# A change to a kernel

A Trainium2 kernel in raw Bass. Each change is traced through the code before it is run; then its result is given, and at the end why.

## The inputs

From the reference program:

~~~python
D_MODEL = 1024
BATCH = 1
SEQ = 1024
DEPTH = 2
CHUNK = 64
D_MIX = D_MODEL
M_HEADS = 4
M_HEAD_DIM = 128
M_WIDTH = M_HEADS * M_HEAD_DIM
CONV_K = 4
A_HEADS = 8
A_KV_HEADS = 2
A_HEAD_DIM = 64
A_WIDTH = A_HEADS * A_HEAD_DIM
A_KV_WIDTH = A_KV_HEADS * A_HEAD_DIM
WINDOW = 128
WIN_CHUNKS = WINDOW // CHUNK
ROPE_THETA = 10000.0
D_FF = 4 * D_MODEL
EPS = 1e-6
SPLIT_SIZES = (M_WIDTH, M_WIDTH, M_WIDTH, M_HEADS, M_HEADS, M_WIDTH, A_WIDTH, A_KV_WIDTH, A_KV_WIDTH)
P_IN = sum(SPLIT_SIZES)
kernel_name = 'hymba_mlstm_swa_block'
_drawn_inputs = setup_inputs
def setup_inputs(seed: int = 0) -> dict:
    key = jax.random.key(seed)
    ks = jax.random.split(key, 16)
    f32 = jnp.float32
    x = jax.random.normal(ks[0], (BATCH, SEQ, D_MODEL), f32)
    norm1_g = 1.0 + 0.02 * jax.random.normal(ks[1], (DEPTH, D_MODEL), f32)
    w_in = jax.random.normal(ks[2], (DEPTH, D_MODEL, P_IN), f32) * D_MODEL ** -0.5
    conv_w = jax.random.normal(ks[3], (DEPTH, CONV_K, 2 * M_WIDTH), f32) * CONV_K ** -0.5
    conv_b = 0.02 * jax.random.normal(ks[4], (DEPTH, 2 * M_WIDTH), f32)
    i_bias = 0.1 * jax.random.normal(ks[5], (DEPTH, M_HEADS), f32)
    f_bias = jnp.broadcast_to(jnp.linspace(3.0, 6.0, M_HEADS, dtype=f32), (DEPTH, M_HEADS)) + 0.1 * jax.random.normal(ks[6], (DEPTH, M_HEADS), f32)
    gate_b = jnp.concatenate([i_bias, f_bias], axis=-1)
    mlstm_norm_g = 1.0 + 0.02 * jax.random.normal(ks[7], (DEPTH, M_WIDTH), f32)
    q_norm_g = 1.0 + 0.02 * jax.random.normal(ks[8], (DEPTH, A_HEAD_DIM), f32)
    k_norm_g = 1.0 + 0.02 * jax.random.normal(ks[9], (DEPTH, A_HEAD_DIM), f32)
    sinks = 0.5 * jax.random.normal(ks[10], (DEPTH, A_HEADS), f32)
    w_out = jax.random.normal(ks[11], (DEPTH, D_MIX, D_MODEL), f32) * D_MIX ** -0.5
    norm2_g = 1.0 + 0.02 * jax.random.normal(ks[12], (DEPTH, D_MODEL), f32)
    w_ff1 = jax.random.normal(ks[13], (DEPTH, D_MODEL, D_FF), f32) * D_MODEL ** -0.5
    w_ff2 = jax.random.normal(ks[14], (DEPTH, D_FF, D_MODEL), f32) * D_FF ** -0.5
    return {'x': x, 'norm1_g': norm1_g, 'w_in': w_in, 'conv_w': conv_w, 'conv_b': conv_b,
            'gate_b': gate_b, 'mlstm_norm_g': mlstm_norm_g, 'q_norm_g': q_norm_g, 'k_norm_g': k_norm_g,
            'sinks': sinks, 'w_out': w_out, 'norm2_g': norm2_g, 'w_ff1': w_ff1, 'w_ff2': w_ff2}
def setup_inputs(seed=0):
    import zlib
    import numpy as np
    out = dict(_drawn_inputs(seed))
    spreads = {}
    factors = {'norm1_g': 3.334,
     'conv_b': 6.906,
     'mlstm_norm_g': 5.852,
     'q_norm_g': 8.0,
     'k_norm_g': 8.0,
     'sinks': 8.0}
    for name, (base, spread) in spreads.items():
        noise = np.random.default_rng([zlib.crc32(name.encode()), seed]).standard_normal(out[name].shape)
        drawn = base * np.exp(spread * noise) if base else spread * noise
        out[name] = __import__('jax').numpy.asarray(drawn.astype(out[name].dtype))
    for name, factor in factors.items():
        out[name] = (out[name] * factor).astype(out[name].dtype)
    return out
~~~

## The kernel

This version passes the check below. Parts that the changes do not touch are left out, as marked.

~~~python
import math
from contextlib import ExitStack
import concourse.bass as bass
from concourse import mybir
F32 = mybir.dt.float32
F32R = mybir.dt.float32r
BF16 = mybir.dt.bfloat16
ALU = mybir.AluOpType
ACT = mybir.ActivationFunctionType
AX = mybir.AxisListType
P = 128
D = 1024
S = 1024
DEPTH = 2
NT = S // P
# ... lines 16 to 20 left out
CH = FF // 256
# ... lines 22 to 31 left out
RING = 4
def trunk_kernel(nc, x, wtoken, wstream, rows, norm_g, cols, rope, consts, selector, out):
    LN_KAPPA = math.log(4.0 * math.sqrt(P))
    es = ExitStack()
    with es:
        def sem(name):
            return es.enter_context(nc.semaphore(name))
# ... lines 39 to 66 left out
        raw = [ring_r(f"raw{s}", [P, 4 * GW], F32) for s in range(RING)]
# ... lines 68 to 73 left out
        whi = [br(f"whi{s}", [P, D], F32R) for s in range(RING)]
        br = Region(ahi1_at)
        wlo = [br(f"wlo{s}", [P, D], F32R) for s in range(RING)]
# ... lines 77 to 199 left out
        ps = es.enter_context(nc.psum_tensor("ps", [P, 8, 512], F32))
# ... lines 201 to 213 left out
        s_raw = [sem(f"s_raw{s}") for s in range(RING)]
        w_hi, w_lo, w_more = sem("w_hi"), sem("w_lo"), sem("w_more")
        s_half, s_mult = sem("s_half"), sem("s_mult")
        n_ss, n_v, n_rs, n_y, n_tr, n_hi, n_lo = [sem(f"n_{n}") for n in ("ss", "v", "rs", "y", "tr", "hi", "lo")]
        s_spill = sem("s_spill")
        a_gN, a_ln, a_logf = [sem(f"a_{n}") for n in ("gN", "ln", "logf")]
        a_b, a_bN, a_aN, a_row, a_rz, a_max = [sem(f"a_{n}") for n in ("b", "bN", "aN", "row", "rz", "max")]
# ... lines 221 to 227 left out
        b_one = sem("b_one")
        b_qkt, b_qS, b_kp, b_sc, b_max = [sem(f"b_{n}") for n in ("qkt", "qS", "kp", "sc", "max")]
        b_p, b_es, b_pt, b_pa, b_pd, b_pv, b_den, b_rd, b_ctx, b_ct, b_at = [
            sem(f"b_{n}") for n in ("p", "es", "pt", "pa", "pd", "pv", "den", "rd", "ctx", "ct", "at")]
        b_ao = [sem(f"b_ao{b}") for b in range(2)]
        b_go = [sem(f"b_go{b}") for b in range(2)]
        b_g, b_ev, b_tap, b_cv, b_th, b_si, b_gs, b_pad = [
            sem(f"b_{n}") for n in ("g", "ev", "tap", "cv", "th", "si", "gs", "pad")]
# ... lines 236 to 242 stand in the diff
            sem(f"c_{n}") for n in ("num", "kv", "up", "den", "sq", "rs", "hn")]
        c_ht, c_mix, c_mh, c_ml, c_op, c_x, c_ah, c_al = [sem(f"c_{n}") for n in ("ht", "mix", "mh", "ml", "op", "x", "ah", "al")]
        m1_raw = [sem(f"m1_raw{c}") for c in range(2)]
        m1_sum, m1_hi, m1_lo = [sem(f"m1_{n}") for n in ("sum", "hi", "lo")]
        m2_raw, m2_sum, m2_hi, m2_lo = [sem(f"m2_{n}") for n in ("raw", "sum", "hi", "lo")]
        t_sum, t_hi, t_lo = [sem(f"t_{n}") for n in ("sum", "hi", "lo")]
        f_m, f_m1, f_w, f_rel, f_sq, y_m, y_acc = [sem(n) for n in ("f_m", "f_m1", "f_w", "f_rel", "f_sq", "y_m", "y_acc")]
        y_res = sem("y_res")
# ... lines 251 to 268 left out
        LAST = CH // 2 - 1
# ... lines 270 to 281 left out
        def out_raw(k):
            return rx[k - 4][:] if k in (4, 5) else raw[(1 + k if k < 4 else k - 5) % RING][:, 0:D]
        def out_split(eng, l, k):
            if k in (4, 6):
                eng.wait_ge(w_lo, l * U + (UA + UB + RING + {4: 1, 6: 2}[k]))
# ... lines 287 to 292 left out
        def _(sp):
            sp.dma_start(ident[:], consts[0]).then_inc(s_const, 16)
            def unit_a(l, n, slot):
                sp.wait_ge(w_lo, l * U + max(n + 1, RING))
                sp.dma_start(raw[slot][:], wtoken[l, n]).then_inc(s_raw[slot], 16)
            def unit(l, n, slot):
                sp.wait_ge(w_lo, l * U + (n + 1))
                k = n - (UA + UB)
                at = n - UA if k < 0 else UB + ROW[k]
                sp.dma_start(raw[slot][:, 0:D], wstream[l, at]).then_inc(s_raw[slot], 16)
            for l in range(DEPTH):
                def load_par(l):
                    sp.dma_start(rowp[:], rows[l].partition_broadcast(P)).then_inc(s_par, 16)
                    sp.dma_start(pcol[:], cols[l]).then_inc(s_par, 16)
                    sp.dma_start(sel[:], selector).then_inc(s_par, 16)
                if l == 0:
# ... lines 309 to 315 stand in the diff
                    sp.dma_start(tri[:], consts[1]).then_inc(s_mask, 16)
                for n in range(RING, UA):
                    unit_a(l, n, n % RING)
                def load_qk(i, a):
                    sp.dma_start(zq[a][:], zD[i, :, ZA:ZA + 640]).then_inc(b_zq[a], 16)
                    sp.dma_start(ropeT[a][:], rope[i]).then_inc(b_zq[a], 16)
                sp.wait_ge(a_done, l * (3 * NT) + 2 * NT)
                for a in range(2):
                    sp.wait_ge(a_out[a], l * 96 + 3 * 16 + 1)
                    load_qk(a, a)
                for p in range(3):
                    unit(l, UA + p, (2 + p) % RING)
# ... lines 328 to 331 left out
                sp.dma_start(rowD[:, 0].rearrange("t h c -> h t c"), Mneg[:].rearrange("h (t c) -> h t c", c=P)).then_inc(r_st, 16)
                sp.wait_ge(a_eR, l + 1)
                alone(sp)
                sp.dma_start(rowD[:, 1].rearrange("t h c -> h t c"), eRow[:].rearrange("h (t c) -> h t c", c=P)).then_inc(r_st, 16)
# ... lines 336 to 355 left out
                def load_b(j, last):
                    if not last:
# ... lines 358 to 364 left out
                        for k in range(3):
                            s = (2 + k) % RING
                            sp.wait_ge(w_lo, l * U + (j * 3 + k) + (UA + RING + 1))
# ... lines 368 to 372 left out
                    else:
                        for k in range(RING):
                            unit(l, UA + UB + k, (1 + k) % RING)
# ... lines 376 to 401 left out
                sp.wait_ge(r_st, (l + 1) * 32)
# ... lines 403 to 418 left out
                def load_x(i, p, store):
                    sp.wait_ge(c_x, l * (2 * NT) + (i * 2 - 2))
# ... lines 421 to 436 left out
                sp.wait_ge(w_lo, l * U + (UA + UB + RING + 2))
# ... lines 438 to 444 left out
                for t in (NT - 2, NT - 1):
                    sp.wait_ge(c_x, l * (2 * NT) + (t * 2 + 4))
# ... lines 447 to 471 left out
                with sp.Fori(2, LAST) as j:
                    stream_1(j, 0); stream_1(j, 1)
                stream_1(LAST, 0)
# ... lines 475 to 495 left out
                store_ul(LAST, 0)
# ... lines 497 to 510 left out
                store_u(LAST, 1)
# ... lines 512 to 576 left out
        per_layer = [slotA[s] + slotB[s] + slotC[s] for s in range(RING)]
# ... lines 578 to 581 left out
        def unit_raw(n, more=False):
            _, _, c, w = MORE[n // 2] if more else BLOCK[n // 2]
            return raw[n % RING][:].rearrange("p (k c) -> p k c", c=GW)[:, :, c:c + w]
        def unit_in(n, tensors, more=False):
            g, c, _, w = MORE[n // 2] if more else BLOCK[n // 2]
            return tensors[g][:, n % 2 * 4:n % 2 * 4 + 4, c:c + w]
        def ahead(n):
            return {5: (6, 7)}.get(n, ())
        ahi, alo = (ahi0, ahi1, ahi2), (alo0, alo1, alo2)
        @block.scalar
        def _(act):
            def split_a(l, n):
                for m in ahead(n):
                    landed(act, l, m % RING, m // RING, 0)
                    nc.scalar.copy(unit_in(m, ahi, True), unit_raw(m, True))
                landed(act, l, n % RING, n // RING, 0)
                nc.scalar.copy(unit_in(n, ahi), unit_raw(n)).then_inc(w_hi, 1)
            def more_hi(l):
                for m in (2, 3):
                    landed(act, l, m, 0, 0)
                    e = nc.scalar.copy(unit_in(m, ahi, True), unit_raw(m, True))
                e.then_inc(w_more, 1)
            def split_hi(l, slot, before, use, dst):
                landed(act, l, slot, before, use)
                nc.scalar.copy(dst, raw[slot][:, 0:D]).then_inc(w_hi, 1)
            def square(nb, n):
                t = tile_of(nb, n)
                if nb > 0 and nb % 2 == 0:
                    act.wait_ge(y_acc, y_done(nb // 2 - 1, t % 4 // 2))
                else:
                    act.wait_ge(s_x[t], 16)
                act.wait_ge(n_ss, nb * NT + (n + 1))
                nc.scalar.activation(junk[:], xs[:, t, :], ACT.Square, accum_out=ssA[:, n:n + 1]).then_inc(n_ss, 1)
            def norm_hi(nb, n):
                t = tile_of(nb, n)
                act.wait_ge(n_tr, nb * NT + (n + 1 + 2))
# ... lines 618 to 624 stand in the diff
                def evacuate(g, t):
                    b = t % 4
                    q = g * 2 + t // 4
                    act.wait_ge(a_done, l * (3 * NT) + g * NT + (t + 1))
                    act.wait_ge(a_out[b], (l * 96 + q * 16) + 1)
                    if q > 0 and g < 2:
                        act.wait_ge(a_gN, l * NT + (min(g * NT + t, NT + 3) - 3))
                    nc.scalar.copy(zst[b][:, 0:GC[g]], ps[:, G + t % 2, 0:GC[g]]).then_inc(a_ev, 1)
                    act.wait_ge(a_ev, l * (3 * NT) + g * NT + (t + 1 + 2))
                    act.dma_start(zD[tile_of(l * 2, t) if g == 0 else t, :, G0[g]:G0[g] + GC[g]], zst[b][:, 0:GC[g]]).then_inc(a_out[b], 16)
                def square_qk(a, T, n):
                    act.wait_ge(b_zq[a], n * 32 + 32)
                    if a == 0:
                        act.wait_ge(b_rq, T + 1)
                    else:
                        act.wait_ge(b_ss, T)
                    nc.scalar.activation(rc[:], zq[a][:], ACT.Square).then_inc(b_sq, 1)
# ... lines 642 to 652 stand in the diff
                    if 2 <= t < 6:
                        if t == 2 and l > 0:
                            act.wait_ge(y_m, l * YM)
                        split_a(l, t)
                    if t >= 1:
                        evacuate(0, t - 1)
                evacuate(0, NT - 1)
                act.wait_ge(a_gN, (l + 1) * NT)
# ... lines 661 to 682 left out
                def step_b(j, last):
# ... lines 684 to 729 left out
                    def split(k, jj):
                        s = (2 + k) % RING
                        if not (isinstance(jj, int) and jj == 0):
# ... lines 733 to 736 left out
                    if isinstance(j, int) and j == 0:
# ... lines 738 to 758 left out
                def decays(j, p, first):
                    i = j * 2 + p
                    T = l * NT + i
                    act.wait_ge(c_msk, T + 1)
# ... lines 763 to 768 left out
                def att_hi(j, p):
                    T = l * NT + j * 2 + p
                    act.wait_ge(c_in[p], (l * 4 + j) * 32 + 32)
                    act.wait_ge(c_op, T * 2 + 2)
                    nc.scalar.copy(mxh[p][:, 0:4, :], att[p][:]).then_inc(c_ah, 1)
                def split_out(k):
                    if k in (4, 5):
                        act.wait_ge(s_par, l * 80 + 80)
                    else:
                        s = (1 + k if k < 4 else k - 5) % RING
                        landed(act, l, s, slotA[s] + slotB[s], k // 6)
                    nc.scalar.copy(woh[ROW[k]], out_raw(k)).then_inc(w_hi, 1)
# ... lines 781 to 795 left out
                def square_x(j, p):
                    i = j * 2 + p
                    act.wait_ge(c_x, l * (2 * NT) + (i * 2 + 2))
# ... lines 799 to 809 left out
                def chunk(j, p, jn):
                    decays(jn, 1 - p, False); squares(j, p); att_hi(jn, 1 - p); mix_hi(j, p); square_x(j, p)
                with act.Fori(1, NT // 2 - 1) as j:
                    chunk(j, 0, j); chunk(j, 1, j + 1)
                J = NT // 2 - 1
                chunk(J, 0, J)
                squares(J, 1); mix_hi(J, 1); square_x(J, 1)
                def plain_hi(i, q):
                    act.wait_ge(m1_raw[i], l * (16 * CH) + 32)
# ... lines 819 to 825 stand in the diff
                    r = ORD1[pos]
                    if isinstance(j, int) and j == 1 and c == 0:
                        act.wait_ge(f_m, l * FM + {1: 4, 6: 7, 5: 7, 2: 4, 7: 4, 3: 8, 4: 4}[r])
                    else:
                        act.wait_ge(f_m, made(l, j, c - 1, r))
                    if r in (1, 2, 4):
                        act.wait_ge(m1_raw[c], l * (16 * CH) + (j * 32 + 32))
                    else:
                        act.wait_ge(m1_sum, l * (4 * (CH - STD)) + (j * 8 + (4 * (c - STD) + {5: 1, 6: 2, 7: 3, 3: 4}[r])))
# ... lines 835 to 848 left out
                    act.wait_ge(f_m, count)
                    act.wait_ge(u_lst, l * (64 * CH) + (j * 128 + 64 * (c - 1)))
                    nc.scalar.copy(uf[c % 2][:, A12, :], ps[:, 4 * (c % 2), :]).then_inc(f_m1, 1)
                def u_his(j, c):
                    for part in range(2):
                        act.wait_ge(u_sum, l * (4 * CH) + (j * 8 + (4 * c + (3, 4)[part])))
                        if part == 0 and not (isinstance(j, int) and j == 0 and c == 0):
                            act.wait_ge(u_hst, l * (64 * CH) + (j * 128 + 64 * c))
                        if part == 0:
# ... lines 858 to 863 stand in the diff
                        for b in range(2):
                            act.dma_start(uD[j * 2 + c, b, :, i0:i1, 0, :], uh[:, i0:i1, b * 256:b * 256 + 256].bitcast(F32)).then_inc(u_hst, 16)
                def sum_hi(n, t):
                    act.wait_ge(t_sum, l * 11 + (7, 8, 9, 11)[n])
                    if t == 3:
                        nc.scalar.copy(b_at_h[12], hTf[:, 1, 1, 0:4, :]).then_inc(t_hi, 1)
                    else:
                        nc.scalar.copy(t_at[t][:, 0], tf[t][:, 1]).then_inc(t_hi, 1)
                def plainly(t):
                    bank = norm_bank(nb, t)
# ... lines 874 to 888 stand in the diff
                    plain_hidden(0, n, a, hf)
                sum_hi(0, 1); sum_hi(1, 2)
                for n, (a, hf) in enumerate(((0, 1), (1, 1))):
                    plain_hidden(0, n + 2, a, hf)
                sum_hi(2, 4)
                u_his(0, 0)
                w1_hi(1, 0, 0)
                plain_hidden(1, 0, 0, 1); plain_hidden(1, 1, 1, 1)
                w1_hi(1, 0, 1)
# ... lines 898 to 901 left out
                def phase_1(j, c):
                    s = c % 2
                    jp, cp = (j - 1, 1) if c == 0 else (j, 0)
                    jn, cn = (j, 1) if c == 0 else (j + 1, 0)
                    if isinstance(j, int) and j == 1 and c == 0:
                        plain_hidden(1, 3, 1, 0)
                        w1_hi(j, c, 5)
                    else:
                        hidden(jp, cp, 3, A12, None, f_w, added(l, jp, cp, 5))
                    w1_hi(j, c, 6)
                    first_copy(j, c, made(l, j, c, 1))
                    u_his(jp, cp)
# ... lines 914 to 921 left out
                with act.Fori(2, LAST) as j:
                    phase_1(j, 0); phase_1(j, 1)
                phase_1(LAST, 0)
# ... lines 925 to 933 left out
                hidden(LAST, 0, 3, A12, None, f_w, added(l, LAST, 0, 5))
                w1_hi(LAST, 1, 6)
                first_copy(LAST, 1, FZ + POSZ[1] + 1)
                u_his(LAST, 0)
                w2_hi(0, 1, f_m, FZ + POSZ[2] + 1)
                hidden(LAST, 1, 0, A11, None, f_w, AZ + 1)
                w2_hi(0, 5, f_m, FZ + POSZ[5] + 1)
                hidden(LAST, 1, 1, A22, None, f_w, AZ + 5)
                w2_hi(0, 6, f_m, FZ + POSZ[7] + 1)
                w2_hi(0, 3, f_m, FZ + POSZ[7] + 1)
                hidden(LAST, 1, 2, A21, None, f_w, AZ + 6)
                w2_hi(0, 7, f_m, FZ + POSZ[7] + 1)
# ... lines 946 to 951 stand in the diff
                phase_2(0)
                u_his(LAST, 1)
                with act.Fori(1, GR - 1) as g:
                    phase_2(g)
                if l + 1 < DEPTH:
                    for n in range(4):
                        square(l * 2 + 2, n)
                    act.wait_ge(y_m, l * YM + (YM - 7 + 3))
                    split_a(l + 1, 0)
                    norm_hi(l * 2 + 2, 0)
                    split_a(l + 1, 1)
                    more_hi(l + 1)
                    norm_hi(l * 2 + 2, 1)
        @block.gpsimd
        def _(pool):
            pool.sem_inc(w_lo, RING)
            nc.gpsimd.memset(half[:], -0.5).then_inc(s_half, 1)
            pool.wait_ge(s_half, 1)
            def lo(l, n, slot, hi_ap, lo_ap):
                pool.wait_ge(w_hi, l * U + n + 1)
                nc.gpsimd.tensor_tensor(lo_ap, raw[slot][:, 0:D], hi_ap.bitcast(F32), ALU.subtract).then_inc(w_lo, 1)
            def scale(nb, t):
                pool.wait_ge(n_ss, nb * NT + (t + 2))
                alone(pool)
                nc.gpsimd.tensor_scalar(ssA[:, t:t + 1], ssA[:, t:t + 1], 1.0 / D, EPS, ALU.mult, ALU.add).then_inc(n_v, 1)
                pool.wait_ge(n_v, nb * NT + (t + 1))
                nc.gpsimd.tensor_tensor(rsA[:, t:t + 1], ssA[:, t:t + 1], half[:, 0:1], ALU.pow).then_inc(n_rs, 1)
            def more_lo(l):
                pool.wait_ge(w_more, 2 * l + 1)
                for m in (2, 3):
                    e = nc.gpsimd.tensor_tensor(unit_in(m, alo, True), unit_raw(m, True), unit_in(m, ahi, True).bitcast(F32), ALU.subtract)
# ... lines 983 to 992 stand in the diff
                for t in (6, 7):
                    scale(nb, t)
            for l in range(DEPTH):
                def tables(a, T, n):
                    pool.wait_ge(b_zq[a], n * 32 + 32)
                    pool.wait_ge(b_rc, T + 1)
                    for m in range(2):
                        g = rowp[:, m * DH:(m + 1) * DH].rearrange("p (a d) -> p a d", a=2)
# ... lines 1001 to 1022 left out
                def unit_a(n):
                    pool.wait_ge(w_hi, l * U + (n + 1))
                    for m in ahead(n):
                        nc.gpsimd.tensor_tensor(unit_in(m, alo, True), unit_raw(m, True), unit_in(m, ahi, True).bitcast(F32), ALU.subtract)
                    nc.gpsimd.tensor_tensor(unit_in(n, alo), unit_raw(n), unit_in(n, ahi).bitcast(F32), ALU.subtract).then_inc(w_lo, 1)
# ... lines 1028 to 1035 left out
                for n in range(RING, UA):
# ... lines 1037 to 1059 left out
                def masked(j, p):
                    pool.wait_ge(c_rin[p], (l * 4 + j) * 16 + 16)
                    nc.gpsimd.tensor_tensor(mgB[p], mgB[p], maskf[:].unsqueeze(1).to_broadcast([P, MH, P]), ALU.add).then_inc(c_msk, 1)
                def att_lo(j, p):
                    T = l * NT + (j * 2 + p)
                    pool.wait_ge(c_ah, T + 1)
                    nc.gpsimd.tensor_tensor(mxl[p][:, 0:4, :], att[p][:], mxh[p][:, 0:4, :].bitcast(F32), ALU.subtract).then_inc(c_al, 1)
# ... lines 1067 to 1069 left out
                def lo_out(k):
                    pool.wait_ge(w_hi, l * U + (UA + UB + k + 1))
                    nc.gpsimd.tensor_tensor(wol[ROW[k]], out_raw(k), woh[ROW[k]].bitcast(F32), ALU.subtract).then_inc(w_lo, 1)
# ... lines 1073 to 1079 left out
                def mix_lo(j, p):
                    pool.wait_ge(c_mh, l * NT + (j * 2 + p) + 1)
                    nc.gpsimd.tensor_tensor(mxl[p][:, 4:8, :], mixf[:], mxh[p][:, 4:8, :].bitcast(F32), ALU.subtract).then_inc(c_ml, 1)
# ... lines 1083 to 1105 left out
                def plain_lo(i, q):
                    pool.wait_ge(m1_hi, l * FM + (4 * i + q + 1))
                    s = SLOT[PLAIN[i][q]]
                    nc.gpsimd.tensor_tensor(w1s[:, s, 1, :], w1_plain(i, q), w1s[:, s, 0, :].bitcast(F32), ALU.subtract).then_inc(m1_lo, 1)
                plain_lo(0, 0); plain_lo(0, 1)
                for _ in range(6):
                    pool.sem_inc(w_lo, 1)
                def w1_lo(j, c, pos):
# ... lines 1114 to 1116 left out
                    nc.gpsimd.tensor_tensor(w1s[:, s, 1, :], w1_from(r), w1s[:, s, 0, :].bitcast(F32), ALU.subtract).then_inc(m1_lo, 1)
                def w2_lo(g, r):
                    pool.wait_ge(m2_hi, l * (7 * GR) + (g * 7 + (POS2[r] + 1)))
                    nc.gpsimd.tensor_tensor(w2s[r][:, 1], w2_from(r), w2s[r][:, 0].bitcast(F32), ALU.subtract).then_inc(m2_lo, 1)
# ... lines 1121 to 1129 left out
                with pool.Fori(2, LAST + 1) as j:
# ... lines 1131 to 1136 left out
                if l + 1 < DEPTH:
                    def unit_next(n):
                        pool.wait_ge(w_hi, (l + 1) * U + (n + 1))
                        for m in ahead(n):
                            nc.gpsimd.tensor_tensor(unit_in(m, alo, True), unit_raw(m, True), unit_in(m, ahi, True).bitcast(F32), ALU.subtract)
                        nc.gpsimd.tensor_tensor(unit_in(n, alo), unit_raw(n), unit_in(n, ahi).bitcast(F32), ALU.subtract).then_inc(w_lo, 1)
# ... lines 1143 to 1147 left out
        def _(pe):
            pe.sem_inc(n_tr, 2)
            for s_ in (b_sc, b_pt, b_pv):
                pe.sem_inc(s_, 1)
            pe.sem_inc(c_op, 4)
            def norm_t(nb, t):
# ... lines 1154 to 1157 left out
                elif nb % 2 == 0 and nb > 0 and t == 1:
                    pe.wait_ge(n_lo, nb * NT + 3)
                else:
                    pe.wait_ge(n_lo, nb * NT + (t + 1))
                for k in range(KT):
                    mm = pe.transpose(ps[:, bank + k // 4, (k % 4) * P:(k % 4) * P + P], ybuf[t % 2][:, k * P:(k + 1) * P], ident[:])
                mm.then_inc(n_tr, 1)
# ... lines 1165 to 1173 left out
            for l in range(DEPTH):
                def tile(g, n):
# ... lines 1176 to 1178 left out
                    for k in range(KT):
                        if n == 0 and k == 0:
                            pe.wait_ge(w_lo, l * U + (4 * g + 2 + RING))
# ... lines 1182 to 1191 left out
                for t in range(NT):
# ... lines 1193 to 1196 left out
                    pe.wait_ge(n_lo, l * (2 * NT) + (max(t, 1 if l > 0 else 0) + 1 + 2))
# ... lines 1198 to 1204 left out
                def rows_t():
                    pe.wait_ge(a_aN, l + 1)
                    pe.wait_ge(n_lo, l * (2 * NT) + (NT + 2))
# ... lines 1208 to 1225 left out
                def step_b(j, first, last):
                    T = [l * NT + j * 2, l * NT + (j * 2 + 1)]
                    H = l * 24 + j * 6
                    def big(x):
                        k3 = x // 2
                        s = (2 + k3) % RING
                        if x % 2 == 0:
                            pe.wait_ge(w_lo, l * U + j * 3 + (UA + k3 + 1 + RING))
# ... lines 1234 to 1320 left out
                step_b(MH - 1, False, True)
                def row(p, n, k):
                    w, m = slice(n * 512, (n + 1) * 512), (k + 4) % KT
                    for a, b in ((mxh, woh), (mxh, wol), (mxl, woh)):
                        mm = pe.matmul(ps[:, G + n, :], a[p][:, m, :], b[k][:, w],
                                       start=(k == 4 and a is mxh and b is woh), stop=(k == 3 and a is mxl), skip_group_check=True)
                    return mm
                def project(T, p, n, att_part, mix_part):
                    if att_part:
# ... lines 1330 to 1342 stand in the diff
                    second = isinstance(j, int) and i == 1
                    if not first:
                        if not second:
                            scores_c(j, p, i, T)
                            project(T - 1, 1 - p, 0, True, False)
                        pe.wait_ge(c_mix, T)
                        keys_t()
                    pe.wait_ge(c_wd, T + 1)
                    pe.wait_ge(c_in[p], (l * 4 + j) * 32 + 32)
# ... lines 1352 to 1361 left out
                    if not first and not second:
                        project(T - 1, 1 - p, 0, False, True)
# ... lines 1364 to 1370 left out
                    if first:
# ... lines 1372 to 1374 left out
                        pe.wait_ge(c_x, T * 2 + 2)
                        for k in range(4):
                            out_split(pe, l, k)
                            for n in range(2):
                                row(p, n, ROW[k])
                    elif second:
                        pe.wait_ge(c_mh, T)
                        pe.wait_ge(c_ml, T)
                        for k in range(4, 8):
                            out_split(pe, l, k)
                            for n in range(2):
                                mm = row(1 - p, n, ROW[k])
                                if k == 7:
                                    mm.then_inc(c_op, 1)
                    else:
                        project(T - 1, 1 - p, 1, True, True)
                    pe.wait_ge(c_hn, T + 1)
                    pe.wait_ge(c_wd, T + 1)
                    for h in range(MH):
                        mm = pe.transpose(ps[:, TB + 1, h * P:(h + 1) * P], hn[:, h, :], ident[:])
                    mm.then_inc(c_ht, 1)
                step_c(0, 0, True); step_c(0, 1, False)
                step_c(1, 0, False); step_c(1, 1, False)
                with pe.Fori(2, NT // 2) as j:
                    step_c(j, 0, False)
# ... lines 1400 to 1406 stand in the diff
                nb = l * 2 + 1
                def plain(out_ap, i, a, th, c0, n):
                    pairs = []
                    for k in range(KT):
                        s, c = SLOT[PLAIN[i][2 * a + k // 4]], (k % 4) * P
                        pairs.append((w1s[:, s, 0, c:c + P], w1s[:, s, 1, c:c + P], hT[:, th, 0, k, c0:c0 + n], hT[:, th, 1, k, c0:c0 + n]))
                    return three(out_ap, pairs)
                for q in range(4):
                    pe.wait_ge(n_lo, nb * NT + (2 * q + 2 + 2))
                    for a in range(2):
# ... lines 1417 to 1424 left out
                        if 2 * q + a + 3 in (3, 4):
                            pe.wait_ge(t_cp, l * 2 + (2 * q + a + 1))
# ... lines 1427 to 1448 left out
                def pair_1(j, c):
                    o = 4 * (c % 2)
                    pe.wait_ge(f_rel, l * (4 * CH) + (j * 8 + 4 * (c - 1)))
                    for pos, (r, bank, first) in enumerate(((1, 0, True), (6, 1, True), (5, 2, True), (2, 0, False), (7, 3, True), (3, 2, False), (4, 3, False))):
# ... lines 1453 to 1455 left out
                        if isinstance(j, int) and j == 1 and c == 0 and r in (5, 6, 4, 7):
# ... lines 1457 to 1459 left out
                with pe.Fori(2, LAST) as j:
                    pair_1(j, 0); pair_1(j, 1)
                pair_1(LAST, 0)
                pe.wait_ge(f_rel, l * (4 * CH) + 4 * (CH - 2))
                for r, bank, first in ((1, 4, True), (2, 0, True), (6, 5, True), (5, 6, True), (4, 1, True), (7, 7, True), (3, 6, False)):
                    pe.wait_ge(m1_lo, made(l, LAST, 1, r))
# ... lines 1466 to 1507 left out
        def _(dve):
            V = nc.vector
            dve.sem_inc(n_lo, 2)
# ... lines 1511 to 1519 left out
            for s_ in (b_si, b_ev, b_rc, b_den, y_res, c_x):
                dve.sem_inc(s_, 2)
            dve.sem_inc(b_one, 1)
            def scale(nb, n):
                dve.wait_ge(n_rs, nb * NT + (n + 1))
                dve.wait_ge(n_tr, nb * NT + (n + 1))
# ... lines 1526 to 1528 left out
            def norm_lo(nb, n):
                t = tile_of(nb, n)
                bank = norm_bank(nb, n)
                dve.wait_ge(n_hi, nb * NT + (n + 1))
                V.tensor_tensor(hT[:, t // 4, 1, :, (t % 4) * P:(t % 4) * P + P], ps[:, bank:bank + 2, :].rearrange("p b (k c) -> p (b k) c", c=P),
                                hT[:, t // 4, 0, :, (t % 4) * P:(t % 4) * P + P].bitcast(F32), ALU.subtract).then_inc(n_lo, 1)
            for l in range(DEPTH):
# ... lines 1536 to 1553 left out
                        dve.wait_ge(b_qkt, T)
                    V.tensor_tensor(rq[:, 0:4].rearrange("p m g d -> p g m d"),
                                    rc[:, 0:512].rearrange("p (g m d) -> p g m d", g=2, d=DH),
                                    rsb[a][:, 0:AH].rearrange("p (g m) -> p g m", g=2).unsqueeze(3).to_broadcast([P, 2, 4, DH]), ALU.mult)
                    V.tensor_tensor(rq[:, 4], rc[:, 512:640].rearrange("p (g d) -> p g d", d=DH),
                                    rsb[a][:, AH:AH + 2].unsqueeze(2).to_broadcast([P, 2, DH]), ALU.mult).then_inc(b_rq, 1)
                def gates(t):
                    dve.wait_ge(a_ev, l * (3 * NT) + (t + 1 + 2))
                    V.tensor_tensor(gN[:, tile_of(l * 2, t), :], zst[t % 4][:, ZG:ZG + 8], rowp[:, 136:144], ALU.add).then_inc(a_gN, 1)
# ... lines 1563 to 1571 stand in the diff
                        dve.wait_ge(s_par, l * 80 + 48)
                        V.tensor_scalar(rowp[:, 0:DH], rowp[:, 0:DH], DH ** -0.5, None, ALU.mult).then_inc(s_mult, 1)
                        V.tensor_scalar(nsink[:], rowp[:, 128:136], -1.0, None, ALU.mult)
                    if t >= (2 if l == 0 else 4):
                        gates(t - 2 if l == 0 else t - 4)
                for t in range(NT - 2 if l == 0 else NT - 4, NT):
                    gates(t)
                dve.wait_ge(a_gN, (l + 1) * NT)
                dve.wait_ge(a_ln, l * 3 + 3)
                V.scalar_tensor_tensor(logf[:].rearrange("p (t h) -> p t h", h=MH), gN[:, :, 4:8], 0.0,
                                       gln[:].rearrange("p (t h) -> p t h", h=MH), ALU.min, ALU.subtract).then_inc(a_logf, 1)
# ... lines 1583 to 1587 left out
                V.tensor_tensor(aN[:].rearrange("p (t h) -> p t h", h=MH), gN[:, :, 0:4],
                                bN[:].rearrange("p (t h) -> p t h", h=MH), ALU.subtract).then_inc(a_aN, 1)
# ... lines 1590 to 1599 left out
                V.tensor_tensor(eRow[:].rearrange("h (t c) -> h t c", c=P), Minit[:].unsqueeze(2).to_broadcast([MH, NT, P]),
                                Mneg[:].rearrange("h (t c) -> h t c", c=P), ALU.subtract).then_inc(a_max, 1)
# ... lines 1602 to 1604 left out
                V.scalar_tensor_tensor(emN[:], ps[:, OB + 1, 64:64 + NT * MH], LN_KAPPA, bN[:], ALU.add, ALU.subtract).then_inc(a_em, 1)
# ... lines 1606 to 1623 left out
                def lo_out(k):
                    dve.wait_ge(w_hi, l * U + (UA + UB + k + 1))
                    V.tensor_tensor(wol[ROW[k]], out_raw(k), woh[ROW[k]].bitcast(F32), ALU.subtract).then_inc(c_wl, 1)
# ... lines 1627 to 1725 left out
                def step_c(j, p, first, last):
                    i = j * 2 + p
                    T = l * NT + i
                    second = isinstance(j, int) and i == 1
# ... lines 1730 to 1786 left out
                def residual(l, j, p, n, back):
                    i1 = (j * 2 + p) - back
                    dve.wait_ge(c_op, l * (2 * NT) + (i1 * 2 + (n + 5)))
# ... lines 1790 to 1795 left out
                    V.tensor_tensor(xs[:, i1, c], ps[:, G + n, :], xt[q][:, c], ALU.add).then_inc(c_x, 1)
                step_c(0, 0, True, False)
                step_c(0, 1, False, False)
                step_c(1, 0, False, False)
                step_c(1, 1, False, False)
                with dve.Fori(2, NT // 2 - 1) as j:
                    step_c(j, 0, False, False)
                    step_c(j, 1, False, False)
                step_c(NT // 2 - 1, 0, False, False)
                step_c(NT // 2 - 1, 1, False, True)
                residual(l, NT // 2, 0, 0, 1)
# ... lines 1807 to 1814 stand in the diff
                        dve.wait_ge(s_spill, l * (32 * NT) + 32 * NT)
                    if t >= 4:
                        bank, c = norm_bank(nb, t), (t - 4) * P
                        norm_lo(nb, t)
                        V.tensor_tensor(tf[1][:, 1, :, c:c + P], ps[:, bank, :].rearrange("p (k c) -> p k c", c=P), tf[1][:, 0, :, c:c + P], ALU.subtract).then_inc(t_sum, 1)
                        if t + 2 < NT:
                            scale(nb, t + 2)
                        dve.wait_ge(t_sum, l * 11 + (2 * t - 7))
                        V.tensor_tensor(tf[2][:, 1, :, c:c + P], ps[:, bank + 1, :].rearrange("p (k c) -> p k c", c=P), tf[1][:, 1, :, c:c + P], ALU.subtract).then_inc(t_sum, 1)
                    else:
                        norm_lo(nb, t)
                        scale(nb, t + 2)
                SUB = ALU.subtract
                def u_sum_n(j, c, i):
                    n = l * (4 * CH) + (j * 8 + 4 * c)
                    u = uf[c % 2]
                    if i == 0:
                        dve.wait_ge(f_sq, n + (4 if isinstance(j, int) and j == 0 else 3))
                    if i == 3:
                        dve.wait_ge(f_sq, n + 4)
                    if i >= 2:
                        dve.wait_ge(u_sum, n + (2 * i - 3))
                    out_, a, b, op = ((1, A21, A22, ALU.add), (A21, A11, A21, ALU.subtract), (2, 1, A11, ALU.subtract), (3, A12, 2, ALU.subtract))[i]
                    V.tensor_tensor(u[:, out_, :], u[:, a, :], u[:, b, :], op).then_inc(u_sum, 1)
                def u_sums(j, c):
                    for i in range(4):
                        u_sum_n(j, c, i)
                def u_los(j, c, part):
                    i0, i1 = PARTS[part]
                    if part == 0:
                        dve.wait_ge(u_sum, l * (4 * CH) + (j * 8 + (4 * c + 4)))
                    dve.wait_ge(u_hi, l * (2 * CH) + (j * 4 + (2 * c + part + 1)))
                    u = uf[c % 2][:, i0:i1, :]
                    V.tensor_tensor(u.bitcast(F32R), u, uh[:, i0:i1, :].bitcast(F32), ALU.subtract).then_inc(u_lo, 1)
                def w1_sums(j, c):
# ... lines 1850 to 1854 left out
                    V.tensor_tensor(sS[:, 1, :], sS[:, 0, :], a11, ALU.subtract).then_inc(m1_sum, 1)
                    V.tensor_tensor(a21, a11, a21, ALU.subtract).then_inc(m1_sum, 1)
                    dve.wait_ge(m1_sum, n + 2)
                    V.tensor_tensor(sS[:, 2, :], a12, sS[:, 1, :], ALU.subtract).then_inc(m1_sum, 1)
# ... lines 1859 to 1869 left out
                u_los(0, 0, 0)
                u_los(0, 0, 1)
# ... lines 1872 to 1877 left out
                def phase_1(j, c):
                    o = 4 * (c % 2)
                    u = uf[c % 2]
                    jp, cp = (j - 1, 1) if c == 0 else (j, 0)
                    jn, cn = (j, 1) if c == 0 else (j + 1, 0)
                    plain_before = isinstance(j, int) and j == 1 and c == 0
                    if plain_before:
                        dve.wait_ge(f_m, made(l, j, c, 6))
                        dve.wait_ge(f_m1, l * (CH - STD) + (j * 2 + (c - 1)))
                        V.tensor_tensor(u[:, A12, :], ps[:, o + 1, :], u[:, A12, :], ALU.add).then_inc(f_w, 1)
                        t_lo_of(2, 4)
                    else:
# ... lines 1890 to 1908 stand in the diff
                    V.tensor_tensor(u[:, A22, :], ps[:, o + 3, :], u[:, A22, :], ALU.add).then_inc(f_w, 1)
                    w1_sums(jn, cn)
                    dve.wait_ge(f_m, made(l, j, c, 3))
                    V.tensor_tensor(u[:, A21, :], ps[:, o + 2, :], u[:, A12, :], ALU.add).then_inc(f_w, 1)
                phase_1(1, 0); phase_1(1, 1)
                with dve.Fori(2, LAST) as j:
                    phase_1(j, 0); phase_1(j, 1)
                phase_1(LAST, 0)
                def w2_sum(g, n):
# ... lines 1918 to 1923 left out
                    V.tensor_tensor(out_, a, b, ALU.subtract).then_inc(m2_sum, 1)
# ... lines 1925 to 1944 left out
                dve.wait_ge(f_m, made(l, LAST, 0, 4))
                V.tensor_tensor(uf[0][:, A12, :], ps[:, 3, :], uf[0][:, A12, :], ALU.add).then_inc(f_w, 1)
                u_sums(LAST, 0)
# ... lines 1948 to 1952 left out
                u_los(LAST, 0, 0)
# ... lines 1954 to 1956 left out
                u_los(LAST, 0, 1)
# ... lines 1958 to 1969 left out
                for n, r in enumerate(ORD2):
# ... lines 1971 to 1973 left out
                    if n < 4:
                        u_sum_n(LAST, 1, n)
# ... lines 1976 to 1979 left out
                for n, r in enumerate(ORD2):
                    add(1, 0, r, False)
                    if n in (2, 4):
                        u_los(LAST, 1, n // 2 - 1)
# ... lines 1984 to 2000 left out
                for n, r in enumerate(ORD2):
                    add(7, 1, r, False)
                    if l + 1 < DEPTH:
# ... lines 2004 to 2006 left out
                        if n == 3:
                            norm_lo(nb, 0)
                            scale(nb, 2)
                        if n == 5:
                            norm_lo(nb, 1)
# ... lines 2012 to 2058 left out
~~~

## The check

Each version is built for the chip and then run in the instruction-level simulator with its race detector on. The run must end, and the outputs must be finite and agree with the reference within bounds. A version can fail by a data race, a semaphore race, a deadlock, NaN or inf, wrong values, a read of memory that it has not written, or a refusal by the build. The simulator fills memory that was never written with NaN and refuses most reads of bytes that still belong to an earlier tile.

## Change 1, to the kernel above

~~~diff
--- before.py
+++ after.py
@@ -236,7 +236,7 @@
         c_in = [sem(f"c_in{b}") for b in range(2)]
         c_xt = [sem(f"c_xt{b}") for b in range(2)]
         c_one, c_wl = sem("c_one"), sem("c_wl")
-        r_st, c_msk, t_cp = sem("r_st"), sem("c_msk"), sem("t_cp")
+        r_st, c_msk, t_cp, c_ap = sem("r_st"), sem("c_msk"), sem("t_cp"), sem("c_ap")
         c_rin = [sem(f"c_rin{b}") for b in range(2)]
         c_st, c_kt, c_ks, c_p, c_wd, c_kw, c_scl = [sem(f"c_{n}") for n in ("st", "kt", "ks", "p", "wd", "kw", "scl")]
         c_num, c_kv, c_up, c_den, c_sq, c_rs, c_hn = [
@@ -309,7 +309,7 @@
                     sp.dma_start(gB[:], norm_g[l, 0].partition_broadcast(P)).then_inc(s_gain, 16)
                     for n in range(4):
                         unit_a(l, n, n)
-                    for t in range(3, NT):
+                    for t in range(2, NT):
                         sp.dma_start(xs[:, t, :], x_t[t]).then_inc(s_x[t], 16)
                     load_par(l)
                     sp.dma_start(maskf[:], consts[2]).then_inc(s_mask, 16)
@@ -618,7 +618,7 @@
                 bank = norm_bank(nb, n)
                 nc.scalar.copy(hT[:, t // 4, 0, :, (t % 4) * P:(t % 4) * P + P],
                                ps[:, bank:bank + 2, :].rearrange("p b (k c) -> p (b k) c", c=P)).then_inc(n_hi, 1)
-            for t in range(3):
+            for t in range(2):
                 act.dma_start(xs[:, t, :], x_t[t]).then_inc(s_x[t], 16)
             act.sem_inc(s_spill, 16 * NT)
             for l in range(DEPTH):
@@ -642,11 +642,12 @@
                 if l == 0:
                     square(l * 2, 0); square(l * 2, 1)
                     split_a(l, 0)
-                    square(l * 2, 2)
+                    norm_hi(l * 2, 0)
                     split_a(l, 1)
                     more_hi(l)
+                    square(l * 2, 2)
                 for t in range(NT):
-                    if l == 0 or t >= 2:
+                    if t >= (1 if l == 0 else 2):
                         norm_hi(l * 2, t)
                     if t + 3 < NT and (l == 0 or t >= 1):
                         square(l * 2, t + 3)
@@ -819,7 +820,7 @@
                     nc.scalar.copy(w1s[:, SLOT[PLAIN[i][q]], 0, :], w1_plain(i, q)).then_inc(m1_hi, 1)
                 act.wait_ge(c_kv, (l + 1) * NT)
                 plain_hi(0, 0); plain_hi(0, 1)
-                act.wait_ge(n_tr, (l * 2 + 1) * NT + (2 + 2))
+                act.wait_ge(c_ap, l + 1)
                 norm_hi(l * 2 + 1, 0); norm_hi(l * 2 + 1, 1)
                 nb = l * 2 + 1
                 def w1_hi(j, c, pos):
@@ -858,6 +859,9 @@
                             act.wait_ge(f_sq, l * (4 * CH) + (j * 8 + (4 * c + 4)))
                         i0, i1 = PARTS[part]
                         nc.scalar.copy(uh[:, i0:i1, :], uf[c % 2][:, i0:i1, :]).then_inc(u_hi, 1)
+                    if not (isinstance(j, int) and j == LAST and c == 0):
+                        u_his_out(j, c)
+                def u_his_out(j, c):
                     for part in range(2):
                         i0, i1 = PARTS[part]
                         act.wait_ge(u_hi, l * (2 * CH) + (j * 4 + (2 * c + part + 1)))
@@ -874,15 +878,18 @@
                     act.wait_ge(n_tr, nb * NT + (t + 1 + 2))
                     nc.scalar.copy(tf[1][:, 0, :, t * P:(t + 1) * P], ps[:, bank, :].rearrange("p (k c) -> p k c", c=P))
                     return nc.scalar.copy(b21[:, :, t * P:(t + 1) * P], ps[:, bank + 1, :].rearrange("p (k c) -> p k c", c=P))
+                act.wait_ge(c_op, l * (2 * NT) + (2 * NT + 4))
+                plain_hi(0, 2); plain_hi(0, 3)
                 act.wait_ge(n_lo, nb * NT + (2 + 2))
+                act.wait_ge(c_x, l * (2 * NT) + (2 * NT + 2))
                 for t in range(2):
                     plainly(t).then_inc(t_cp, 1)
-                plain_hi(0, 2); plain_hi(0, 3)
-                square(nb, NT - 1)
                 for t in range(2, NT):
                     if t < 4:
                         plainly(t)
                     norm_hi(nb, t)
+                    if t == 3:
+                        square(nb, NT - 1)
                     if t >= 4:
                         plain_hi(1, t - 4)
                 for n, (a, hf) in enumerate(((0, 0), (1, 0))):
@@ -946,6 +953,7 @@
                 hidden(LAST, 1, 3, A12, None, f_w, AZ + 7)
                 w2_hi(0, 2, f_m, FZ + POSZ[3] + 1)
                 w2_hi(0, 4, f_m, FZ + POSZ[3] + 1)
+                u_his_out(LAST, 0)
                 def phase_2(g):
                     for r in ORD2:
                         w2_hi(g + 1, r, y_m, l * YM + (g * 14 + (7 + POS2[r] + 1)))
@@ -983,10 +991,10 @@
                 e.then_inc(w_more, 1)
             def scales_and_units(nb, unit, more):
                 scale(nb, 0); scale(nb, 1)
-                unit(0); unit(1)
                 more(0)
                 for t in (2, 3, 4):
                     scale(nb, t)
+                pool.wait_ge(w_lo, RING + 2)
                 unit(2)
                 scale(nb, 5)
                 unit(3)
@@ -1330,13 +1338,14 @@
                         pe.wait_ge(c_al, T + 1)
                         pe.wait_ge(c_x, T * 2 + (n + 1))
                         for k in range(4, KT):
-                            row(p, n, k)
+                            mm = row(p, n, k)
                     if mix_part:
                         pe.wait_ge(c_mh, T + 1)
                         pe.wait_ge(c_ml, T + 1)
                         for k in range(4):
                             mm = row(p, n, k)
                         mm.then_inc(c_op, 1)
+                    return mm
                 def step_c(j, p, first):
                     i = j * 2 + p
                     T = l * NT + i
@@ -1400,7 +1409,7 @@
                     step_c(j, 1, False)
                 project(l * NT + (NT - 1), 1, 0, True, True)
                 norm_t(l * 2 + 1, 0)
-                project(l * NT + (NT - 1), 1, 1, True, False)
+                project(l * NT + (NT - 1), 1, 1, True, False).then_inc(c_ap, 1)
                 norm_t(l * 2 + 1, 1)
                 project(l * NT + (NT - 1), 1, 1, False, True)
                 norm_t(l * 2 + 1, 2)
@@ -1563,9 +1572,15 @@
                 if l == 0:
                     scale(l * 2, 0)
                     scale(l * 2, 1)
+                    dve.wait_ge(w_hi, 1)
+                    V.tensor_tensor(unit_in(0, alo), unit_raw(0), unit_in(0, ahi).bitcast(F32), ALU.subtract).then_inc(w_lo, 1)
                 for t in range(NT):
                     if l == 0 or t >= 2:
                         norm_lo(l * 2, t)
+                        if l == 0 and t == 0:
+                            dve.wait_ge(w_hi, 2)
+                            dve.wait_ge(w_lo, RING + 1)
+                            V.tensor_tensor(unit_in(1, alo), unit_raw(1), unit_in(1, ahi).bitcast(F32), ALU.subtract).then_inc(w_lo, 1)
                         if t + 2 < NT:
                             scale(l * 2, t + 2)
                     if t == (1 if l == 0 else 3):
@@ -1807,8 +1822,8 @@
                 nb = l * 2 + 1
                 scale(nb, 2)
                 norm_lo(nb, 0)
+                norm_lo(nb, 1)
                 residual(l, NT // 2, 0, 1, 1)
-                norm_lo(nb, 1)
                 scale(nb, 3)
                 for t in range(2, NT):
                     if t == 4:
@@ -1890,19 +1905,16 @@
                         dve.wait_ge(f_m, made(l, jp, cp, 4))
                         up = uf[1 - c % 2][:, A12, :]
                         V.tensor_tensor(up, ps[:, (4 - o) + 3, :], up, ALU.add).then_inc(f_w, 1)
-                    early = isinstance(j, int) and j == 1 and c == 1
-                    for i in range(2 if early else 4):
-                        u_sum_n(jp, cp, i)
+                    u_sum_n(jp, cp, 0); u_sum_n(jp, cp, 1)
                     if not plain_before:
                         dve.wait_ge(f_m, made(l, j, c, 6))
                         dve.wait_ge(f_m1, l * (CH - STD) + (j * 2 + (c - 1)))
                         V.tensor_tensor(u[:, A12, :], ps[:, o + 1, :], u[:, A12, :], ALU.add).then_inc(f_w, 1)
-                    if early:
-                        u_sum_n(jp, cp, 2); u_sum_n(jp, cp, 3)
-                    u_los(jp, cp, 0)
+                    u_sum_n(jp, cp, 2); u_sum_n(jp, cp, 3)
                     dve.wait_ge(f_m, made(l, j, c, 5))
                     dve.wait_ge(f_w, added(l, j, c, 1))
                     V.tensor_tensor(u[:, A22, :], ps[:, o + 2, :], u[:, A12, :], ALU.add).then_inc(f_w, 1)
+                    u_los(jp, cp, 0)
                     u_los(jp, cp, 1)
                     dve.wait_ge(f_m, made(l, j, c, 7))
                     dve.wait_ge(f_w, added(l, j, c, 2))
~~~

### Trace

**Step 1, the hunks in order.**
- New semaphore `c_ap`.
- `xs` tile 2 is loaded by sp instead of ScalarE, still on `s_x[2]`.
- ScalarE layer 0: `norm_hi(0,0)` goes before `split_a(l,1)`, and `square(l * 2, 2)` after `more_hi`.
- ScalarE waits `c_ap` instead of `n_tr` before the second norm.
- The `uD` stores of `uh` become `u_his_out`, postponed for (LAST,0).
- `plain_hi(0,2)` and `(0,3)` move up behind a `c_op` wait; a `c_x` wait is added; `square(nb,7)` moves behind `norm_hi(nb,3)`.
- Pool drops units 0 and 1 and waits `w_lo` at RING+2; VectorE computes them.
- `project` returns `mm`; PE increments `c_ap`.
- VectorE: `norm_lo(nb,1)` moves before the last residual; phase_1 moves the u sums 2 and 3 and `u_los`.

**Step 2, `w_lo` with two incrementing engines.** Can a wait be met by the wrong increment? Pool starts with `pool.sem_inc(w_lo, RING)`, value 4. Sp's units 0 to 3 wait 4, so `w_hi` = 1 can only follow that value. VectorE waits `w_hi` 1 and makes 5; it then waits `w_hi` 2 and `w_lo` RING+1 = 5, and makes 6. Pool waits 6 before `unit(2)` makes 7. Each step is ordered after the one before. Sp's unit 4 waits 5 and reloads `raw[0]` after VectorE has read it; unit 5 waits 6. Unit 6 waits 7, and `more(0)`, which reads `raw[2]`, precedes `unit(2)` on Pool's queue. The chain is linear.

**Step 3, start-up deadlock.**
- ScalarE squares 0 and 1; Pool scales 0 and 1; VectorE scales 0 and 1. PE's `norm_t` 0 needs `n_lo` 1, and VectorE starts it at 2.
- ScalarE's `norm_hi(0,0)` needs `n_tr` 3, which no weight unit gates.
- VectorE's unit 0 needs `split_a(0)`, which is ahead of that `norm_hi`.
- `norm_lo(0)` follows, then unit 1 after `split_a(1)`. VectorE's `scale(2)` needs Pool's `scale(2)`, which needs `more_hi` and then square 2; ScalarE issues both without waiting on unit 1.
- At t=1 `evacuate(0,0)` needs PE's wait at `w_lo` 6, which VectorE reaches at t=0.
- At t=2 Pool's `unit(2)` gets `w_hi` 3 from `split_a(l, 2)`. At t=0 `norm_hi` is not repeated for tile 0, since the test begins at 1.

No cycle appears. Layer 1's Pool calls are partly left out; the printed `more(0)` and the constant wait suit a layer-0 call, and `unit_next` still exists for layer 1.

**Step 4, operand legality.** VectorE's new subtract has SBUF inputs starting at partition 0 and writes `alo`. `unit_in`, `unit_raw` and `alo` are defined before the vector block, and `ahead(0)` and `ahead(1)` are empty, so nothing is omitted. `split_a` writes `ahi` before the increment that VectorE waits for.

**Step 5, `c_ap`.** `project(..., 1, True, False)` now assigns `mm` in the attention loop, so `.then_inc(c_ap, 1)` has a matmul: one per layer, matching `l + 1`. Matmuls finish in program order, so it covers the attention reads. The old wait also covered `norm_t(1)`. Does `norm_hi(nb,0)` now collide with that transpose? Under the old wait both transposes finished before either was read, so their banks must differ. `norm_hi` still waits for its own `n_tr`, and the new order is sound there.

**Step 6, residual behind `norm_lo(nb,1)`.** The old `n_lo` ≥ nb·NT+4 implied that the last residual had read `ps[:, G + 1, :]`. It no longer does. Who used that implication?
- ScalarE: `c_x` at 16l+18 restores it. VectorE starts at 2 and each layer adds 16, so 18 means both halves of tile 7. `square(nb,7)`, which itself waits only `s_x`, is behind it.
- `plain_hi(0,2)` precedes that `c_x` wait, but it has `c_op` at 16l+20: 4 initial plus 16, all projections finished. Whether its slots share bytes with `xt` depends on lines left out.
- PE: `pe.wait_ge(n_lo, nb * NT + (2 * q + 2 + 2))` at q=0 now passes before residual half 1. The output banks of `plain` are in lines left out. The half-0 residual is still ahead of `norm_lo(0)`, so bank G is safe. Bank G+1 is safe if its first new writer follows `norm_t(3)`, whose `t_cp` ≥ 1 comes from `plainly(0)`, after ScalarE's `c_x` wait. The printed lines show no collision, but this is the thinnest place.

**Step 7, can the residual swap block?** `norm_lo(nb,1)` needs `norm_hi(1)`, which needs `c_ap` and `norm_t(1)`. The attention projection needs `c_x` 16l+16, reached by 2 plus fourteen residuals of tiles 0 to 6. Neither depends on tile 7's residual. `norm_t(2)` needs `scale(nb,2)`, which stands earlier on VectorE.

**Step 8, `square(nb,7)` later.** It now follows `norm_hi(3)`, so `norm_t(3)`, which needs `t_cp` 1. If `norm_t(3)` follows the q=0, a=0 products, those use PLAIN entries 0 and 1, whose low parts come from `plain_lo(0, 0); plain_lo(0, 1)`. Entries 2 and 3 serve a=1. VectorE needs scale 7 only after `norm_lo(5)`. A cycle would need Pool's `scale(nb,7)` ahead of `plain_lo(0,0)`, and that placing is left out.

**Step 9, `u_his_out`.** The name is defined before any call. Only literal (LAST,0) skips it, and the later explicit call precedes `u_his(LAST, 1)`, whose `u_hst` wait at LAST·128+64 guards `uh`. Nothing writes `uh` in between, and the total count is unchanged. Of the printed waits in between, `first_copy` uses `u_lst`, while the `w2_hi` and `hidden` calls take `f_m` and `f_w` counts. Sp's lines there are left out.

**Step 10, phase_1 on VectorE.**
- (1,0): `plain_before` adds A12 first, then sums 0 to 3.
- (1,1): the order is the old early one; only `u_los` part 0 moves behind A22.
- (2,0) and (LAST,0): the A12 add needs `f_m1` from `first_copy`. ScalarE issues that after `hidden(jp, cp, 3, ...)` and before `u_his`, so it does not wait for sums 2 and 3. Sum 3's `f_sq` n+4 comes from that same `hidden`, which needs only the earlier `up` add.

The order of `f_w` increments is unchanged: up, A12, A22. `u_los` reads `uh`; the next `u_his` waits for the next `u_sum` increments, which follow `u_los` on VectorE's FIFO queue (the Trainium skill, PSUM page, gives strict FIFO for that engine). The next `first_copy` waits `u_lst` for these stores one phase later. The rotation holds.

**Step 11, weighing.** No printed line yields a certain fault. The riskiest new access is the last residual's read of bank G+1 beside PE's next products, closed in print only by `act.wait_ge(c_x, l * (2 * NT) + (2 * NT + 2))` through `t_cp`. A data race there would be the first alternative, and a Pool-order deadlock the second. The forecast is a pass.

Verdict before the run: it passes the check (chance of passing: 69 in 100).

### Result

The version passed the check. It also gave the right result on a Trainium2 chip.

## Why change 1 passed

A near version failed with a data race:

~~~text
PsumBankConflict: PSUM bank conflict (core 0): Activation READ(ps) and the earlier DVE READ(ps) both use PSUM bank 4, partitions 0-31, and nothing orders them: the earlier instruction is DVE instruction #420 and engine Activation is only synchronized with DVE instructions through #417.
Prior Instruction I-15094 : DVE TensorTensor wait:S[n_hi]>=9 out=[dt.float32r@hT_56_set+4096:[[16384, 128], [512, 8], [1, 128]]] in=[dt.float32@ps_set+2048:[[4096, 128], [1, 1024]], dt.float32@hT_56_set:[[16384, 128], [512, 8], [1, 128]]] op=AluOpType.subtract  update:S[n_lo]++1
[cut]
~~~

From that version to this one:

~~~diff
--- before.py
+++ after.py
@@ -881,12 +881,13 @@
                 act.wait_ge(c_op, l * (2 * NT) + (2 * NT + 4))
                 plain_hi(0, 2); plain_hi(0, 3)
+                act.wait_ge(n_lo, nb * NT + (2 + 2))
+                act.wait_ge(c_x, l * (2 * NT) + (2 * NT + 2))
                 for t in range(2):
                     plainly(t).then_inc(t_cp, 1)
                 for t in range(2, NT):
-                    norm_hi(nb, t)
                     if t < 4:
                         plainly(t)
-                    if t == 2:
-                        act.wait_ge(c_x, l * (2 * NT) + (2 * NT + 2))
+                    norm_hi(nb, t)
+                    if t == 3:
                         square(nb, NT - 1)
                     if t >= 4:
~~~

The place that could most easily have broken is the plain second norm, where two engines read the same transposed banks. `norm_hi(l * 2 + 1, 0); norm_hi(l * 2 + 1, 1)` raises `n_hi`, which frees VectorE's `norm_lo`. ScalarE then reads those banks again in `plainly`.

For tiles 0 and 1, `act.wait_ge(n_lo, nb * NT + (2 + 2))` closes it. `n_lo` starts at 2, so at nb=1 the wait is 12: both `norm_lo` reads are done. For tiles 2 and 3, `plainly(t)` stands before `norm_hi(nb, t)`, so on ScalarE's FIFO queue `n_hi` rises after those reads.

The near version had no such `n_lo` wait and called `norm_hi` before `plainly` at tiles 2 and 3. Its named VectorE instruction waits `n_hi` ≥ 9, which is `norm_lo(1, 0)`; offset 2048 of `ps` is bank 4. The Activation reader is likely `plainly(0)`; the cut message does not show it.

The deciding rule is that two engines may not read one bank and quadrant unordered. It comes from the message, and the Trainium skill's PSUM page agrees: read against read collides. The near version on a chip: not run.

The `c_x` wait, moved ahead of `plainly`, puts the last residual before `t_cp` rises. That residual follows `norm_lo(nb, 1)` on VectorE, so this wait also orders the reads of tiles 0 and 1.

The trace in hindsight. The forecast was right, but no step closed the `plainly` against `norm_lo` reads. Step 6 treated the `n_lo` wait only as lost cover for the last residual.

Step 6 is false in "itself waits only `s_x`": `square` also waits `n_ss`. Step 9 is false in "Of the printed waits in between, `first_copy` uses `u_lst`": `first_copy(LAST, 1, ...)` stands before `u_his(LAST, 0)`, so it is not in between.

Steps 3, 6, 8 and 9 rested partly on left-out lines. The pass settles, for the simulator, the doubts over bank G+1 (step 6) and Pool's order (step 8).

To carry over. When reads of a PSUM bank by two engines are reordered, check that the second engine's read is ordered against every later reread by the first, since the Trainium skill's PSUM page counts read against read as a collision.
